# A change to a kernel

A Trainium2 kernel in raw Bass. Each change is traced through the code before it is run; then its result is given, and at the end why.

## The inputs

From the reference program:

~~~python
D_MODEL = 1024
BATCH = 1
SEQ = 256
DEPTH = 1
DEC_BATCH = 8
DEC_SEQ = 4
PAST_LEN = 2048
PAGE_SIZE = 128
D_MIX = D_MODEL
W_RWKV = D_MIX // 2
N_R = 64
H_R = W_RWKV // N_R
LORA_W = D_MODEL // 16
LORA_A = D_MODEL // 16
LORA_G = D_MODEL // 8
R_PROJ = 3 * W_RWKV + LORA_W + LORA_A + LORA_G
GN_EPS = 64e-5
W_GDN = D_MIX - W_RWKV
D_G = 128
H_G = W_GDN // D_G
GDN_CONV_DIM = 3 * W_GDN
CONV_W = 4
G_PROJ = GDN_CONV_DIM + W_GDN + 2 * H_G
P_TOT = R_PROJ + G_PROJ
GDN_CHUNK = 64
N_MEM = 256
H_X = 4
D_X = D_MODEL // H_X
N_EXPERTS = 32
TOP_K = 4
D_FF = D_MODEL
SWIGLU_LIMIT = 7.0
SWIGLU_ALPHA = 1.702
MOE_BLOCK = 128
RMS_EPS = 1e-6
kernel_name = 'hymba_rwkv7_gdn_memx_moe_step'
F32 = jnp.float32
~~~

The reference program's inputs, by name, type and shape:

~~~text
x_prompt: float32 [1, 256, 1024]
x_sample: float32 [8, 4, 1024]
mem_prompt: float32 [1, 256, 1024]
state_rwkv: float32 [1, 8, 8, 64, 64]
state_rwkv_shift: float32 [1, 8, 1792]
state_gdn: float32 [1, 8, 4, 128, 128]
state_gdn_conv: float32 [1, 8, 3, 1536]
cache_mem_k: float32 [1, 8, 256, 4, 256]
cache_mem_v: float32 [1, 8, 256, 4, 256]
norm_mix: float32 [1, 1024]
w_in: float32 [1, 1024, 3848]
mu_shift: float32 [1, 1792]
w0: float32 [1, 512]
w2_decay: float32 [1, 64, 512]
a0: float32 [1, 512]
a2_iclr: float32 [1, 64, 512]
g2_gate: float32 [1, 128, 512]
k_k: float32 [1, 512]
k_a: float32 [1, 512]
r_k: float32 [1, 8, 64]
lnx_w: float32 [1, 512]
lnx_b: float32 [1, 512]
conv_w: float32 [1, 4, 1536]
a_log: float32 [1, 4]
dt_bias: float32 [1, 4]
gdn_norm_w: float32 [1, 128]
w_out: float32 [1, 1024, 1024]
norm_cross: float32 [1, 1024]
norm_mem: float32 [1, 1024]
wq_x: float32 [1, 1024, 1024]
wk_x: float32 [1, 1024, 1024]
wv_x: float32 [1, 1024, 1024]
wo_x: float32 [1, 1024, 1024]
norm_ffn: float32 [1, 1024]
router_w: float32 [1, 1024, 32]
router_b: float32 [1, 32]
w1_e: float32 [1, 32, 1024, 2048]
b1_e: float32 [1, 32, 2048]
w2_e: float32 [1, 32, 1024, 1024]
b2_e: float32 [1, 32, 1024]
final_norm: float32 [1024]
~~~

## The kernel

This version passes the check below. Parts that the changes do not touch are left out, as marked.

~~~python
from contextlib import ExitStack
import concourse.bass as bass
from concourse import mybir
F32 = mybir.dt.float32
I32 = mybir.dt.int32
ALU = mybir.AluOpType
ACT = mybir.ActivationFunctionType
AXX = mybir.AxisListType.X
P = 128
D = 1024
KC = D // P
TP, NB, TS = 256, 8, 4
NS = NB * TS
T = TP + NS
TILES = [(0, P), (P, P), (TP, NS)]
HR, NR = 8, 64
HG, DG = 4, 128
PAIRS = HR * NR // P
# ... lines 19 to 25 left out
CR = 64
NCR = TP // CR
RW = 1 + TP + NB * (1 + TS)
GW = CW - 1 + TP + NB * (CW - 1 + TS)
NM = 256
# ... lines 31 to 40 left out
        self.sem, self.n = sem, 0
# ... lines 42 to 67 left out
        ps = outer.enter_context(nc.psum_tensor("ps", [P, 8, 512], F32))
        ident = sb(outer, "ident", [P, P])
# ... lines 70 to 85 left out
        sem = semaphores(self.nc, self.outer, "ah")
# ... lines 87 to 133 left out
def mix_heads(nc, a, out, ahead, sb, ps, ident, ones, x, g8, eps, m, st):
# ... lines 135 to 150 left out
    m.plast = sb(st, "plast", [P, PAIRS, NCR + NB])
    m.be = sb(st, "be", [P, NCR * PAIRS, CR])
    m.ka = sb(st, "ka", [P, NCR * PAIRS, CR])
    m.ar = sb(st, "ar", [P, NCR * PAIRS, 2, CR])
# ... lines 155 to 157 left out
    m.v_c = sb(st, "v_c", [P, 18, NR])
    m.xm = sb(st, "xm", [P, R_TILES, T])
    m.qk = m.xm[:, 0:8, :].rearrange("p (j h) t -> p j h t", j=2)
# ... lines 161 to 187 left out
WC = CW - 1 + TP + NB * (CW - 1 + TS)
# ... lines 189 to 191 left out
        self.kind, self.i, self.group, self.at, self.n = kind, i, group, at, n
# ... lines 193 to 196 left out
        at = 0
# ... lines 198 to 209 left out
def front(nc, a, out, sb, ps, ident, ones, x, g8, eps, m):
    with ExitStack() as st:
        sem = semaphores(nc, st, "in")
        lvl, tri, tr64, tr4, stri, head64, blk4, bm4 = m.lvl, m.tri, m.tr64, m.tr4, m.stri, m.head64, m.blk4, m.bm4
        vec, sc, xm = m.vec, m.sc, m.xm
# ... lines 215 to 218 left out
        vrow = sb(st, "vrow", [V_ROWS, P])
        rc = sb(st, "rc", [P, R_PROJ + CONV])
        row = rc[0:1 + NB, 0:R_PROJ]
        prev, cvr, shr = rc[0:NS, 0:R_PROJ], rc[0:NB * NJ, 0:CONV], rc[NB * NJ:NS, 0:R_PROJ]
        h_tm = m.kvb[:, 0:3 * D].rearrange("p (i d) -> p i d", i=3)
        memx = rc[:, 0:2 * D].rearrange("p (i d) -> p i d", i=2)
        junk = m.hTm[:, :, :].rearrange("p c n -> p (c n)").rearrange("p (i n) -> p i n", i=2)
        stat = m.stat
        sprev = sb(st, "sprev", [P, R_TILES, NB])
        cprev = sb(st, "cprev", [P, C_TILES, NB * NJ])
        last = sb(st, "last", [P, R_TILES, 1 + NB])
        lastc = sb(st, "lastc", [P, C_TILES, (1 + NB) * NJ])
        ba = sb(st, "ba", [P, T])
        w2x = sb(st, "w2x", [65, HR * NR])
        a2 = sb(st, "a2", [P, HR * NR])
        g2 = sb(st, "g2", [P, HR * NR])
        dtb = sb(st, "dtb", [P, 2, HG])
        x_in = [sem(f"x_in{i}") for i in range(3)]
        vec_in, mix_in, small_in, tail_in = sem("vec_in"), sem("mix_in"), sem("small_in"), sem("tail_in")
        x_sq, x_root, x_h, x_turned, cleared = (sem(n) for n in ("x_sq", "x_root", "x_h", "x_turned", "cleared"))
        x_kept_by = [sem("x_kept_v"), sem("x_kept_a")]
        x_chain = Count(sem("x_chain"))
        w_in = [sem(f"w_in{i}") for i in range(NG)]
        masks = Count(sem("masks"))
        cols, seq = pieces()
        w_view = a["w_in"][0].rearrange("(p c) n -> p c n", c=KC)
        def load_w(eng, g):
            c0, n = cols[g]
            eng.dma_start(wst[g % NG][:, :, 0:n], w_view[:, :, c0:c0 + n]).then_inc(w_in[g % NG], 16)
        pr = sb(st, "pr", [P, 4, RW])
        pg = sb(st, "pg", [P, 4, GW])
        dif = sb(st, "dif", [P, 2, RW - 1])
        thx = sb(st, "thx", [65, T])
        sg = sb(st, "sg", [P, T])
        wl = sb(st, "wl", [P, 3, HR * NR])
        rkc = sb(st, "rkc", [P, PAIRS])
        v_s = sb(st, "v_s", [P, 2, 2, 2 * NS])
        cwh = sb(st, "cwh", [P, 48])
        gm = sb(st, "gm", [P, HG * NB])
        nrm = sb(st, "nrm", [P, 2, WC])
        once = sb(st, "once", [P, NS])
        first = sb(st, "first", [P, 2, P])
        rw3 = sb(st, "rw3", [P, 3 * PAIRS * T])
        pc, px, pi, av, kk, tmp = (part[:, j * PAIRS * T:(j + 1) * PAIRS * T].rearrange("p (q t) -> p q t", q=PAIRS)
                                   for part in (m.kvb, rw3) for j in range(3))
        cv = m.kvb[:, 0:C_TILES * WC].rearrange("p (i w) -> p i w", i=C_TILES)
# ... lines 265 to 270 stand in the diff
            return ap.rearrange(axis, b=NB)
        prj, ev, pads, mixed, convd = (sem(n) for n in ("prj", "ev", "pads", "mixed", "convd"))
        turned, turned_ok = sem("turned"), sem("turned_ok")
        th_ready, z_done, z_t, wl_ready = (sem(n) for n in ("th", "z", "z_t", "wl"))
        a_done, a_t, sq_ready, ss_done, root, sg_t = (sem(n) for n in ("a", "a_t", "sq", "ss", "root", "sg_t"))
        g_done, gate_ok, cs_done, p_ready, kk_done, k_ok = (sem(n) for n in ("g", "gate", "cs", "p", "kk", "k"))
        rkk, bonus, bonus_used, ka_ok = (sem(n) for n in ("rkk", "bonus", "bonus_used", "ka_ok"))
        v_turned, v_kept, v_spread = sem("v_turned"), sem("v_kept"), sem("v_spread")
        rows_t, moved, stored = sem("rows_t"), sem("moved"), sem("stored")
        bt, x_ok, ex, ln, gs, gc, gm_ok, egc = (sem(n) for n in ("bt", "x", "ex", "ln", "gs", "gc", "gm", "egc"))
        th_v, sq, sqd, gss, groot, inv_ok, spread, n_ok, zth = (
            sem(n) for n in ("th_v", "gsq", "sqd", "gss", "groot", "inv_ok", "spread", "n_ok", "zth"))
        mem_in, mem_sq, mem_root, mem_h, mem_t, mem_ok = (
            sem(f"mem_{n}") for n in ("in", "sq", "root", "h", "turned", "ok"))
        d, z = Count(sem("dve_chain")), Count(sem("zeroed"))
        with nc.Block() as block:
            @block.sync
            def _(sp):
                xp = a["x_prompt"][0].rearrange("(i p) d -> i p d", p=P)
                for i in range(2):
                    sp.dma_start(x[:, i, :], xp[i]).then_inc(x_in[i], 16)
                sp.dma_start(x[:NS, 2, :], a["x_sample"].rearrange("b t d -> (b t) d")).then_inc(x_in[2], 16)
                load_w(sp, 0)
                sp.dma_start(g8[:, 0, :], a["norm_mix"][0].rearrange("(p c) -> p c", c=KC)).then_inc(mix_in, 16)
                rows = [("mu_shift", V_MU, 14), ("a0", V_A0, 4), ("k_k", V_KK, 4), ("k_a", V_KA, 4),
                        ("r_k", V_RK, 4), ("lnx_w", V_LW, 4), ("lnx_b", V_LB, 4), ("conv_w", V_CW, 48),
                        ("gdn_norm_w", V_GN, 1)]
                for name, r0, n in rows:
                    src = a[name][0]
                    src = (src.rearrange("h n -> (h n)") if name == "r_k" else
                           src.rearrange("w n -> (w n)") if name == "conv_w" else src)
                    sp.dma_start(vrow[r0:r0 + n, :], src.rearrange("(r p) -> r p", p=P)).then_inc(vec_in, 16)
                sp.dma_start(cvr, a["state_gdn_conv"][0].rearrange("b j n -> (b j) n")).then_inc(vec_in, 16)
                sp.wait_ge(cleared, 1)
                sp.dma_start(shr, a["state_rwkv_shift"][0]).then_inc(vec_in, 16)
                load_w(sp, 1)
                for i, n in ((1, "norm_cross"), (2, "norm_mem"), (3, "norm_ffn")):
                    sp.dma_start(g8[:, i, :], a[n][0].rearrange("(p c) -> p c", c=KC)).then_inc(small_in, 16)
                load_w(sp, 2)
                sp.dma_start(w2x[0:64, :], a["w2_decay"][0]).then_inc(tail_in, 16)
                sp.dma_start(w2x[64:65, :], a["w0"]).then_inc(tail_in, 16)
                sp.dma_start(a2[64:P, :], a["a2_iclr"][0]).then_inc(tail_in, 16)
                sp.dma_start(g2[:, :], a["g2_gate"][0]).then_inc(tail_in, 16)
                sp.dma_start(dtb[:, 0, :], a["dt_bias"][0].partition_broadcast(P)).then_inc(tail_in, 16)
                sp.dma_start(dtb[:, 1, :], a["a_log"][0].partition_broadcast(P)).then_inc(tail_in, 16)
                sp.wait_ge(turned, 2)
                sp.dma_start(memx, a["mem_prompt"][0].rearrange("(i p) d -> p i d", p=P)).then_inc(mem_in, 16)
# ... lines 318 to 323 stand in the diff
                sp.wait_ge(prj, 1 + max(t for t, q in enumerate(seq) if q.group == 13))
                for p in range(PAIRS):
                    for h in range(2):
                        sp.dma_start(m.stage_c[NR * h:NR * h + NR, p],
                                     a["state_rwkv"][0, :, 2 * p + h].rearrange("b v k -> v b k")).then_inc(m.stage_in, 16)
                sp.wait_ge(prj, 1 + max(t for t, q in enumerate(seq) if q.group == 14))
                m.kv.load(sp, 0)
                sp.wait_ge(stored, 32)
            @block.gpsimd
            def _(pool):
                def keep(ap, pattern, base, cm):
                    masks.step(pool, nc.gpsimd.affine_select(ap, ap, pattern, ALU.is_ge, 0.0, base, cm))
                masks.step(pool, nc.gpsimd.memset(eps[:, 0:1], RMS_EPS))
                masks.step(pool, nc.gpsimd.memset(eps[:, 1:2], GN_EPS))
                masks.step(pool, nc.gpsimd.memset(ident[:], 1.0))
                masks.step(pool, nc.gpsimd.affine_select(ident[:], ident[:], [[-1, P]], ALU.is_equal, 0.0, 0, 1))
                nc.gpsimd.memset(rc[0:NS, CONV:R_PROJ], 0.0).then_inc(cleared, 1)
                nc.gpsimd.memset(pr[:, :, 0:1], 0.0).then_inc(pads, 1)
                pool.wait_ge(pads, 1)
                nc.gpsimd.memset(pg[:, :, 0:NJ], 0.0).then_inc(pads, 1)
                pool.wait_ge(pads, 2)
                nc.gpsimd.memset(thx[64:65, :], 1.0).then_inc(pads, 1)
                pool.wait_ge(pads, 3)
                for ap in (ones[:], blk4[:], tri[:], stri[:], tr64[:, :, :], tr4[:, :, :], bm4[:, :, :]):
                    masks.step(pool, nc.gpsimd.memset(ap, 1.0))
                for ap in (lvl[:, :, :], head64[:]):
                    masks.step(pool, nc.gpsimd.memset(ap, 0.0))
                keep(tri[:], [[1, P]], 0, -1)
                keep(stri[:], [[1, P]], -1, -1)
                for mk in (tr64, tr4):
                    keep(mk[:, 0, :], [[1, P]], -1, -1)
                    keep(mk[:, 1, :], [[1, P]], 0, -1)
                keep(tr64[:, :, 64:], [[0, 2], [0, 64]], -64, 1)
                for j in range(2):
                    v = tr4[:, j, :].rearrange("p (b t) -> p b t", t=TS)
                    keep(v, [[-TS, P // TS], [0, TS]], 0, 1)
                v = blk4[:].rearrange("p (b t) -> p b t", t=TS)
                keep(v, [[-TS, P // TS], [0, TS]], 0, 1)
                keep(v, [[TS, P // TS], [0, TS]], TS - 1, -1)
                keep(bm4[:, :, :], [[-32, 4], [-4, NB]], 0, 1)
                keep(bm4[:, :, :], [[32, 4], [4, NB]], 3, -1)
                for j in range(2):
                    masks.step(pool, nc.gpsimd.memset(head64[64 * j:64 * j + 64, 64 * j:64 * j + 64], 1.0))
                for lv in range(7):
                    B = 1 << lv
                    v = lvl[:, lv, :].rearrange("p (j h b) -> p j h b", h=2, b=B)[:, :, 1, :]
# ... lines 370 to 375 left out
                pool.wait_ge(p_ready, 3 * 4 + 3)
                pool.wait_ge(k_ok, 1)
                nc.gpsimd.tensor_tensor(m.ka[:, :, :].rearrange("r (c p) t -> r p c t", p=PAIRS),
                                        xk[:, :, 0:TP].rearrange("r p (c t) -> r p c t", t=CR),
                                        pi[:, :, 0:TP].rearrange("r p (c t) -> r p c t", t=CR), ALU.mult).then_inc(ka_ok, 1)
# ... lines 381 to 386 left out
            def _(pe):
# ... lines 388 to 431 left out
                def rate():
                    pe.wait_ge(turned_ok, 3)
                    for p in pairs:
                        if p == 3:
                            pe.wait_ge(z_t, 1)
                        nc.tensor.matmul(ps[:, p, 0:T], a2[64:P, p * P:(p + 1) * P], xm[64:P, 12, :], start=True,
                                         stop=True).then_inc(a_done, 1)
                def key_squares():
                    pe.wait_ge(masks.sem, masks.n)
                    pe.wait_ge(sq_ready, 1)
                    for p, b in enumerate((4, 5, 0, 1)):
                        pe.wait_ge(*((z_t, 3) if p < 2 else (a_t, p - 1)))
                        nc.tensor.matmul(ps[:, b, 0:T], head64[:], tmp[:, p, :], start=True, stop=True).then_inc(ss_done, 1)
                def gates():
                    pe.wait_ge(sg_t, 1)
                    for p in pairs:
                        pe.wait_ge(*((a_t, p + 3) if p < 2 else (root, p - 1)))
                        nc.tensor.matmul(ps[:, 2 + p, 0:T], g2[:, p * P:(p + 1) * P], sg[:, :], start=True,
                                         stop=True).then_inc(g_done, 1)
                def decay_sums():
                    pe.wait_ge(wl_ready, 3)
                    pe.wait_ge(root, 4)
                    for p in pairs:
                        if p >= 2:
                            pe.wait_ge(gate_ok, p - 1)
                        for i in range(2):
                            ins = nc.tensor.matmul(ps[:, p, 256 * i:256 * i + 256], wl[:, i, p * P:(p + 1) * P],
                                                   tr64[:, :, :], start=True, stop=True)
                        ins.then_inc(cs_done, 1)
                    pe.wait_ge(gate_ok, 3)
                    for p in pairs:
                        ins = nc.tensor.matmul(ps[:, 4, 64 * p:64 * p + 64], wl[:NS, 2, p * P:(p + 1) * P],
                                               tr4[:NS, :, 0:NS], start=True, stop=True)
                    ins.then_inc(cs_done, 1)
                def bonuses():
                    for p, b in enumerate((5, 0, 1, 2)):
                        pe.wait_ge(*((p_ready, 3 * p) if p else (gate_ok, 4)))
                        pe.wait_ge(rkk, p + 1)
                        nc.tensor.matmul(ps[:, b, 0:T], head64[:], tmp[:, p, :], start=True, stop=True).then_inc(bonus, 1)
                def turn_ba():
                    pe.wait_ge(ev, 15)
                    pe.wait_ge(p_ready, 12)
                    for i in range(2):
                        nc.tensor.matmul(ps[:, 3, 8 * i:8 * i + 8], ba[:, P * i:P * i + P], once[:, 0:8], start=True, stop=True)
                    for h in range(HG):
# ... lines 477 to 493 stand in the diff
                    for p in pairs:
                        r = slice(64 * (p % 2), 64 * (p % 2) + 64)
                        ins = nc.tensor.matmul(ps[r, 0, (p // 2) * P:(p // 2) * P + P], v_s[:, p // 2, p % 2, :], ident[:],
                                               start=True, stop=True)
                    ins.then_inc(v_turned, 1)
                def gate_sums():
                    pe.wait_ge(gs, 1)
                    nc.tensor.matmul(ps[:, 3, 0:8], tri[:], sc[:, S_G, 0:8], start=True, stop=True)
                    nc.tensor.matmul(ps[:, 3, 8:9], tr4[:, 1, :], sc[:, S_G, 8:9], start=True, stop=True)
                    nc.tensor.matmul(ps[:, 3, 16:24], ones[:], sc[:, S_G, 0:8], start=True, stop=True)
                    nc.tensor.matmul(ps[:, 3, 24:25], blk4[:], sc[:, S_G, 8:9], start=True, stop=True)
                    nc.tensor.matmul(ps[:, 3, 32:64], ones[:], gm[:, :], start=True, stop=True).then_inc(gc, 1)
# ... lines 506 to 512 stand in the diff
                    ins.then_inc(rows_t, 1)
                def turn_memory(half):
                    pe.wait_ge(mem_h, 2)
                    pe.wait_ge(*((bonus_used, 4), (mem_ok, 1))[half])
                    for c in range(4 * half, 4 * half + 4):
                        for i in range(2):
                            at = NM * (c % 2) + P * i
# ... lines 520 to 526 stand in the diff
                                               start=True, stop=True, tile_position=(0, NS * i))
                    ins.then_inc(gss, 1)
                def spread_norms(g):
                    pe.wait_ge(inv_ok, g + 1)
                    pe.wait_ge(*((moved, 1), (n_ok, 1))[g])
                    pe.wait_ge(gm_ok, 1)
                    for i in range(HG):
                        r = slice(NS * i, NS * i + NS)
                        ins = nc.tensor.matmul(ps[:, 1 + i, 0:WV], first[r, g, :], nrm[r, g, 0:WV], start=True, stop=True,
                                               tile_position=(NS * i, 0))
                    ins.then_inc(spread, 1)
                def turn_conv_rows():
                    pe.wait_ge(ev, 27)
                    pe.wait_ge(n_ok, 2)
                    for i in range(C_TILES):
                        ins = nc.tensor.transpose(
                            ps[:(1 + NB) * NJ, 1 + i // 4, P * (i % 4):P * (i % 4) + P], lastc[:, i, :], ident[:])
                        if i % 4 == 3:
                            ins.then_inc(rows_t, 1)
                pe.wait_ge(masks.sem, 4)
                idle_products(14)
                turn_x()
                for t in range(len(seq)):
                    project(t)
                    if t == 0:
                        turn_inputs()
                    elif t == 3:
                        decay()
                    elif t == 5:
                        rate()
                    elif t == 7:
                        key_squares()
                    elif t == 9:
                        gates()
                    elif t == 11:
                        decay_sums()
                    elif t == 14:
# ... lines 564 to 571 stand in the diff
                    elif t == 18:
                        gate_sums()
                    elif t == 19:
                        turn_memory(1)
                    elif t == 21:
                        turn_rows()
                    elif t == 23:
                        norms(0, 0)
                    elif t == 26:
                        spread_norms(0)
                        norms(1, 5)
                    elif t == 29:
                        spread_norms(1)
                turn_conv_rows()
            @block.scalar
            def _(act):
                def empty(t):
                    q, b = seq[t], 6 + t % 2
                    act.wait_ge(prj, t + 1)
                    src = ps[:q.n, b, 0:T]
                    if q.kind == "r":
                        if t >= 4:
                            act.wait_ge(mixed, t - 3)
                        v = samples(pr[:, t % 4, 1 + TP:])
                        nc.scalar.copy(pr[:, t % 4, 1:1 + TP], src[:, 0:TP])
                        nc.scalar.copy(v[:, :, 1:], samples(src[:, TP:]))
                        nc.scalar.copy(v[:, :, 0], sprev[:, q.i, :])
                        nc.scalar.copy(last[:, q.i, :], src[:, TP - 1::TS]).then_inc(ev, 1)
                    elif q.kind == "ba":
                        nc.scalar.copy(ba[:, :], ps[:, b, 0:T]).then_inc(ev, 1)
                    elif q.kind == "c":
                        if t >= 19:
                            act.wait_ge(convd, (t - 19) // 2 + 1)
                        s = (t - 15) % 4
                        v = samples(pg[:, s, NJ + TP:])
                        nc.scalar.copy(pg[:, s, NJ:NJ + TP], src[:, 0:TP])
                        nc.scalar.copy(v[:, :, NJ:], samples(src[:, TP:]))
                        nc.scalar.copy(v[:, :, 0:NJ], samples(cprev[:, q.i, :]))
                        nc.scalar.copy(lastc[:, q.i, :].rearrange("p (k j) -> p k j", j=NJ),
                                       src[:, TP - TS:].rearrange("p (k u) -> p k u", u=TS)[:, :, 1:]).then_inc(ev, 1)
                    else:
                        nc.scalar.activation(m.zt[:, q.i, :], src, ACT.Copy, scale=0.5).then_inc(ev, 1)
                def exps(p):
                    act.wait_ge(kk_done, 1)
                    act.wait_ge(cs_done, p + 1)
                    v = ps[:, p, :].rearrange("p (i j t) -> p i j t", i=2, j=2)
                    for dst, j, s in ((px, 0, 1.0), (pc, 1, 1.0), (pi, 1, -1.0)):
                        nc.scalar.activation(dst[:, p, 0:TP].rearrange("p (i t) -> p i t", i=2), v[:, :, j, :],
                                             ACT.Exp, scale=s).then_inc(p_ready, 1)
# ... lines 621 to 635 left out
                for t in range(len(seq)):
                    empty(t)
                    if t == 2:
                        act.wait_ge(mixed, 2)
# ... lines 640 to 650 left out
                    elif t == 6:
                        act.wait_ge(sq_ready, 1)
                        for p in pairs:
# ... lines 654 to 664 left out
                    elif t == 10:
                        for p in pairs:
# ... lines 667 to 671 left out
                    elif t == 14:
                        act.wait_ge(cs_done, 5)
                        v = ps[:, 4, 0:256].rearrange("p (q j t) -> p q j t", q=4, j=2)
                        for dst, j, s in ((px, 0, 1.0), (pc, 1, 1.0), (pi, 1, -1.0)):
                            nc.scalar.activation(dst[:, :, TP:], v[:, :, j, :], ACT.Exp, scale=s).then_inc(p_ready, 1)
                        act.wait_ge(mixed, 14)
                        act.wait_ge(z.sem, 4)
                        for h in range(2):
                            r = slice(64 * h, 64 * h + 64)
                            ins = nc.scalar.copy(v_s[r, :, :, NS * h:NS * h + NS],
                                                 xv[r, :, TP:].rearrange("p (i j) t -> p i j t", i=2))
# ... lines 683 to 708 left out
                    elif t == 22:
# ... lines 710 to 715 left out
                        ins.then_inc(moved, 1)
# ... lines 717 to 739 left out
                ins.then_inc(moved, 1)
            @block.vector
            def _(dve):
                def mix(t):
                    i, s = seq[t].i, t % 4
                    dve.wait_ge(ev, t + 1)
                    d.step(dve, nc.vector.tensor_tensor(dif[:, t % 2, :], pr[:, s, 0:RW - 1], pr[:, s, 1:], ALU.subtract))
                    mu = vec[:, V_MU + i:V_MU + i + 1]
                    nc.vector.scalar_tensor_tensor(xm[:, i, 0:TP], dif[:, t % 2, 0:TP], mu, pr[:, s, 1:1 + TP],
                                                   ALU.mult, ALU.add)
                    nc.vector.scalar_tensor_tensor(samples(xm[:, i, TP:]), samples(dif[:, t % 2, TP:])[:, :, 1:], mu,
                                                   samples(pr[:, s, 1 + TP:])[:, :, 1:], ALU.mult, ALU.add).then_inc(mixed, 1)
# ... lines 752 to 770 left out
                def two(src):
                    return src[:, :, 0:TP], src[:, :, TP + NJ:].rearrange("p h (b u) -> p h b u", b=NB)[:, :, :, 0:TS]
                def normalise(g, dst, tiles):
                    dve.wait_ge(spread, g + 1)
                    src, by = two(cv[:, tiles, :]), two(ps[:, 1:5, 0:WC])
                    to = dst[:, :, 0:TP], dst[:, :, TP:].rearrange("p h (b u) -> p h b u", b=NB)
                    for j in range(2):
                        ins = nc.vector.tensor_tensor(to[j], src[j], by[j], ALU.mult)
                    ins.then_inc(n_ok, 1)
                def products(which):
                    for name, j, f0, f1 in which:
                        big = {"ar": m.ar[:, :, j, :], "be": m.be[:, :, :]}[name]
                        v0, v1 = (f[:, :, 0:TP].rearrange("r p (c t) -> r p c t", t=CR) for f in (f0, f1))
# ... lines 784 to 821 left out
                for t in range(2, 6):
                    mix(t)
                    p = t - 2
                    dve.wait_ge(mixed, t + 1)
# ... lines 826 to 843 left out
                for p in pairs:
                    ins = nc.vector.tensor_scalar(tmp[:, p, :], av[:, p, :], 1.0, vec[:, V_KA + p:V_KA + p + 1],
                                                  ALU.subtract, ALU.mult)
                d.step(dve, ins)
                mix(9)
                dve.wait_ge(kk_done, 1)
                d.step(dve, nc.vector.scalar_tensor_tensor(xk, tmp[:, :, :], 1.0, xk, ALU.add, ALU.mult))
                for p in pairs:
                    nc.vector.scalar_tensor_tensor(tmp[:, p, :], xr[:, p, :], vec[:, V_RK + p:V_RK + p + 1],
                                                   xk[:, p, :], ALU.mult, ALU.mult).then_inc(rkk, 1)
                nc.vector.tensor_tensor(av[:, :, :], kk[:, :, :], av[:, :, :], ALU.mult).then_inc(k_ok, 1)
                for t in range(10, 14):
                    mix(t)
                    if t < 12:
                        i = t - 10
                        dve.wait_ge(mem_root, i + 1)
                        d.step(dve, nc.vector.reciprocal(stat[:, i, 2:3], stat[:, i, 1:2]))
                        nc.vector.tensor_scalar(memx[:, i, :], memx[:, i, :], stat[:, i, 2:3], None,
                                                ALU.mult).then_inc(mem_h, 1)
                dve.wait_ge(masks.sem, masks.n)
                nc.vector.tensor_reduce(m.bmask[:], bm4[:, :, :].rearrange("p m b -> p b m"), AXX, ALU.add)
                for h in range(2):
                    r = slice(NR * h, NR * h + NR)
                    nc.vector.tensor_copy(m.lv64[r, :, :], lvl[r, 0:6, r])
                    nc.vector.tensor_copy(m.tr64h[r, :, :], tr64[r, :, r])
                    nc.vector.tensor_copy(m.id64[r, :], ident[r, r])
                dve.wait_ge(k_ok, 1)
                dve.wait_ge(p_ready, 3 * 4 + 3)
                dve.wait_ge(z.sem, 4)
                products((("ar", 0, px, kk), ("be", 0, av, pi), ("ar", 1, pc, xr)))
                nc.vector.tensor_copy(m.plast[:, :, 0:NCR], pc[:, :, CR - 1:TP:CR])
                nc.vector.tensor_copy(m.plast[:, :, NCR:], pc[:, :, TP + TS - 1::TS])
                dve.wait_ge(mixed, 14)
                for p, b in enumerate((5, 0, 1, 2)):
                    dve.wait_ge(bonus, p + 1)
                    nc.vector.tensor_tensor(m.bv[:, p, :], ps[:, b, 0:T], xv[:, p, :], ALU.mult).then_inc(bonus_used, 1)
                dve.wait_ge(bt, 1)
                for j, rw in ((0, S_BE), (1, S_X)):
                    nc.vector.tensor_copy(sc[:, rw, 0:8].rearrange("p (i h) -> p i h", i=2),
                                          ps[:, 3, 0:16].rearrange("p (i j h) -> p i j h", i=2, j=2)[:, :, j, :])
                    for h in range(HG):
                        r = slice(NS * h, NS * h + NS)
                        ins = nc.vector.tensor_copy(sc[r, rw, 8:9], ps[r, 3, 16 + 4 * j + h:17 + 4 * j + h])
                d.step(dve, ins)
                d.step(dve, nc.vector.tensor_tensor(sc[:, S_X, :], sc[:, S_X, :], sc[:, S_DT, :], ALU.add))
                d.step(dve, nc.vector.tensor_scalar(sc[:, S_Y, :], sc[:, S_X, :], -1.0, None, ALU.mult))
# ... lines 890 to 899 stand in the diff
                nc.vector.tensor_scalar(sc[:, S_BE, :], sc[:, S_BE, :], 0.5, 0.5, ALU.mult, ALU.add)
                d.step(dve, nc.vector.scalar_tensor_tensor(sc[:, S_G, :], sc[:, S_X, :], -1.0, sc[:, S_AL, :],
# ... lines 902 to 908 stand in the diff
                        "p (i v) -> p i v", i=2)[:, :, NR * h:NR * h + NR])
                ins.then_inc(v_kept, 1)
                convolve(1)
                dve.wait_ge(gc, 1)
                nc.vector.tensor_copy(sc[:, S_GC, :], ps[:, 3, 0:9])
                nc.vector.tensor_copy(m.glb[:, :], ps[:, 3, 32:64])
                d.step(dve, nc.vector.tensor_copy(sc[:, S_GL, :], ps[:, 3, 16:25]))
                nc.vector.tensor_tensor(sc[:, S_KT, :], sc[:, S_GL, :], sc[:, S_GC, :], ALU.subtract).then_inc(gm_ok, 1)
                convolve(2)
                silu(0, k_t)
                convolve(3)
                dve.wait_ge(egc, 2)
# ... lines 921 to 926 stand in the diff
                normalise(0, m.qk[:, 0], k_t)
                dve.wait_ge(groot, 2)
                nc.vector.reciprocal(nrm[:, 1, 0:WV], nrm[:, 1, 0:WV]).then_inc(inv_ok, 1)
                dve.wait_ge(th_v, 3)
                nc.vector.scalar_tensor_tensor(m.gv[:, :, 0:TP], th[0][:, :, 0:TP], 1.0, cv[:, v_t, 0:TP], ALU.add,
                                               ALU.mult)
                for h in range(HG):
                    by, src = (samples(ap[:, TP + NJ:])[:, :, 0:TS] for ap in (th[0][:, h, :], cv[:, 8 + h, :]))
                    nc.vector.scalar_tensor_tensor(samples(m.gv[:, h, TP:]), by, 1.0, src, ALU.add, ALU.mult)
                normalise(1, m.qk[:, 1], q_t)
                for k, tiles in enumerate((slice(0, 3), slice(3, 4))):
                    dve.wait_ge(zth, k + 1)
                    nc.vector.scalar_tensor_tensor(m.zt[:, tiles, :], thz[:, tiles], 1.0, m.zt[:, tiles, :], ALU.add,
                                                   ALU.mult)
def over(ap, n, at=1):
    v = ap.unsqueeze(at)
    shape = list(v.shape)
    shape[at] = n
    return v.broadcast_to(shape)
class Inversion:
    def __init__(self, nc, ps, ident, m, sem, flats, own, mb, gmx, tinv, tinvg):
        NGR, U, LV = 3, 8, 6
        low, high = slice(0, NR), slice(NR, P)
        ct, tt, xt = [flats[4], flats[5], own[0]], own[1:4], flats[0:3]
        ct, tt, xt, (gd, tg) = ([v.rearrange("p (u t) -> p u t", u=U) for v in w] for w in (ct, tt, xt, own[4:6]))
        at = [mb[:, 0:U, 0, :], mb[:, U:2 * U, 0, :], gd]
        tr = [tinv[:, 0:U, :], tinv[:, U:2 * U, :], tg]
        gd_ok, cut, init, c_ok, tg_ok = sem("gd"), sem("cut"), sem("init"), sem("c_ok"), sem("tg_ok")
        t_ok = [sem(f"t_ok{g}") for g in range(NGR)]
        x_done, x_ok = [sem(f"x_done{g}") for g in range(NGR)], [sem(f"x_ok{g}") for g in range(NGR)]
        z_done, z_ok = [sem(f"z_done{g}") for g in range(NGR)], [sem(f"z_ok{g}") for g in range(NGR)]
        n_done, n_ok, p_done, p_ok, q_done = (sem(n) for n in ("n_done", "n_ok", "p_done", "p_ok", "q_done"))
        row = (2, 0, 1)
        steps = [(lv, g) for lv in range(1, LV) for g in row]
        order = [(kind, lv, g) for lv in range(1, LV) for kind in "XZ" for g in row]
        emptied = {"X": x_ok, "Z": z_ok}
        bank = {q: (i + 7) % 8 for i, q in enumerate(order)}
        n_bank, p_bank, q_bank = (bank[q] for q in (("X", LV - 1, 2), ("Z", LV - 2, 1), ("Z", LV - 2, 0)))
        def blocks(ap):
            return ap.rearrange("p (u t) -> p u t", u=U)
        def out_of(q):
            return blocks(ps[:, bank[q], :])
        def begin_cuts(pool, mb_ok, rows_done):
            for k, (lv, g) in enumerate(steps):
                if lv > 1:
# ... lines 972 to 1059 left out
class MemoryKV:
    NW = 2
    def __init__(self, nc, a, a_out, w, sem, ident, ps, hTm, kT, vtm):
        self.nc, self.ident, self.ps, self.hTm, self.kT, self.vtm = nc, ident, ps, hTm, kT, vtm
# ... lines 1064 to 1069 left out
        self.src = [a[n][0].rearrange("(p c) n -> p c n", c=KC) for n in ("wk_x", "wv_x")]
# ... lines 1071 to 1073 left out
    def load(self, sp, n):
# ... lines 1075 to 1077 left out
        sp.dma_start(self.w[:, n % self.NW], self.src[n // HX][:, :, DX * (n % HX):DX * (n % HX) + DX]).then_inc(
# ... lines 1079 to 1112 left out
def sample_step(nc, a, out, sb, ps, ident, ones, m):
    with ExitStack() as st:
        sem = semaphores(nc, st, "sa")
# ... lines 1116 to 1139 left out
        vc = m.v_c[:, 16:18, :]
# ... lines 1141 to 1152 left out
        with nc.Block() as block:
# ... lines 1154 to 1303 left out
            def _(dve):
                nc.vector.tensor_copy(gvs[:, :].rearrange("p (h t) -> p h t", h=HG), m.gv[:, :, TP:])
                nc.vector.tensor_copy(ks_c[:, :, :].rearrange("p j (h t) -> p j h t", h=HG),
                                      m.qk[:, :, :, TP:]).then_inc(ks_ok, 1)
# ... lines 1308 to 1332 left out
                for ap, src in ((arm[0], m.ar_s[:, 0].rearrange("p j q t -> p (j q t)")),
                                (arm[1], m.ar_s[:, 1].rearrange("p j q t -> p (j q t)")),
                                (ksm, ks_c[:, :, :].rearrange("p j t -> p (j t)"))):
                    nc.vector.tensor_copy(
                        ap.rearrange("p (b s) -> p b s", s=260)[:, :, 0:256].rearrange(
                            "p b (c u) -> p b c u", u=NS)[:, :, :, 0:TS],
                        src.rearrange("p (c b t) -> p b c t", c=8, b=NB)).then_inc(picked, 1)
# ... lines 1340 to 1377 left out
                nc.vector.tensor_tensor(mst[:, :, :, :], mst[:, :, :, :], over(m.plast[:, :, NCR:], NR, 3),
# ... lines 1379 to 1416 left out
def prompt_chunks(nc, out, sb, ps, ident, ones, m):
    with ExitStack() as st:
        sem = semaphores(nc, st, "pc")
        NU, NG = NCR * PAIRS, 2 * HG
# ... lines 1421 to 1426 left out
        tinv = sst_flat[:, 0:NU * CR].rearrange("p (u t) -> p u t", u=NU)
        tinvg = sst_flat[:, NU * CR:NU * CR + NG * P].rearrange("p (u t) -> p u t", u=NG)
# ... lines 1429 to 1439 left out
        order = ([("kt", 0), ("kt", 1), ("vt", 0), ("vt", 1)] + [("mb", c) for c in range(2)]
                 + [("row", 0), ("row", 1)] + [("gm", i, h) for i in range(2) for h in range(2)]
                 + [("mb", c) for c in range(2, NCR)] + [("mk", c) for c in range(NCR)]
# ... lines 1443 to 1456 left out
        def products(pe):
            for i, q in enumerate(order):
# ... lines 1459 to 1470 left out
                elif q[0] in ("kt", "vt"):
                    src = m.qk[:, 0] if q[0] == "kt" else m.gv
                    for h in range(HG):
                        ins = nc.tensor.transpose(ps[:, b, P * h:P * h + P], src[:, h, P * q[1]:P * q[1] + P],
# ... lines 1475 to 1481 left out
                elif q[0] == "gm":
                    t = slice(P * q[1], P * q[1] + P)
                    for j in range(2):
                        h = 2 * q[2] + j
                        ins = nc.tensor.matmul(ps[:, b, 256 * j:256 * j + 256].rearrange(
                            "p (j t) -> p j t", j=2), m.qk[:, 0, h, t], m.qk[:, :, h, t], start=True, stop=True)
# ... lines 1488 to 1588 left out
        def scan_r(c):
            u0 = PAIRS * c
            each_head(lambda p: ([(ps[:, 0, cols[p]], m.ar[:, u0 + p, 0, :], ms[:, c % 2, p, :])] if c else []) + [
                (ps[:, 0, cols[p]], mk[:, u0 + p, 0, :], m.v_c[:, u0 + p, :])], r_done)
# ... lines 1593 to 1595 left out
        def scan_w(pe, i):
            if i:
                pe.wait_ge(r0_ok, 1)
            src = r0 if i else vt
            each(lambda h: [(ps[:, 6, P * h:P * h + P], tinvg[:, 4 * i + h, :], src[:, h, :])], w_done)
        def scan_my(pe, c):
# ... lines 1602 to 1605 left out
            each_head(lambda p: [(ps[:, 3, cols[p]], ka_tm[:, u0 + p, :], m.v_c[:, u0 + p, :]),
                                 (ps[:, 3, cols[p]], be_tm[:, u0 + p, :], un[:, p, :])], m_done)
            each_head(lambda p: ([(ps[:, 2, cols[p]], m.ar[:, u0 + p, 1, :], ms[:, c % 2, p, :])] if c else []) + [
                (ps[:, 2, cols[p]], mk[:, u0 + p, 1, :], m.v_c[:, u0 + p, :]),
# ... lines 1610 to 1622 left out
        with nc.Block() as block:
# ... lines 1624 to 1636 left out
            def _(pe):
# ... lines 1638 to 1648 left out
                for c in range(1, NCR):
# ... lines 1650 to 1652 left out
                    if c == 2:
                        pe.wait_ge(s_ok, 1)
                        for j, b in ((0, 4), (1, 5)):
                            for h in range(HG):
                                ins = nc.tensor.matmul(ps[:, b, P * h:P * h + P], m.qk[:, j, h, P:2 * P], ss[:, h, :],
# ... lines 1658 to 1673 left out
                pe.wait_ge(m_ok, NCR)
                for p in range(PAIRS):
                    for r in heads:
                        ins = nc.tensor.matmul(ps[r, 5, NR * p:NR * p + NR], ms[r, NCR % 2, p, :], ident[r, r],
# ... lines 1678 to 1680 left out
            def _(act):
# ... lines 1682 to 1685 left out
                for c in range(NCR):
# ... lines 1687 to 1700 left out
            def _(dve):
# ... lines 1702 to 1705 left out
                for c in range(NCR):
# ... lines 1707 to 1742 left out
def read_out(nc, out, sb, ps, ident, eps, m, ahead):
    with ExitStack() as st:
        sem = semaphores(nc, st, "ro")
# ... lines 1746 to 1754 left out
        with nc.Block() as block:
# ... lines 1756 to 1781 left out
            def _(dve):
# ... lines 1783 to 1804 left out
                def scaled(r, p, cols, src):
                    return nc.vector.tensor_scalar(yT[r, p, cols], src, m.vec[r, V_LW + p:V_LW + p + 1],
# ... lines 1807 to 1828 left out
            def _(pe):
# ... lines 1830 to 1832 left out
                for p in range(PAIRS):
                    for c in range(NCR):
                        for h in range(2):
                            r = slice(64 * h, 64 * h + 64)
                            ins = nc.tensor.matmul(ps[r, p, CR * c:CR * c + CR], y[r, PAIRS * c + p, :], ident[r, r],
# ... lines 1838 to 1849 left out
def attention(nc, a, out, ahead, sb, ps, ident, ones, x, g8, stat, eps, m):
    with ExitStack() as st:
        sem = semaphores(nc, st, "at")
        oT = ahead.oT = sb(ahead.outer, "oT", [P, KC, T])
        with ExitStack() as s0:
# ... lines 1855 to 1864 left out
            with ExitStack() as s1:
# ... lines 1866 to 1877 left out
                with nc.Block() as block:
# ... lines 1879 to 1980 left out
                    def _(dve):
# ... lines 1982 to 1986 left out
                        def keep(i, cs, done):
                            t0, n = TILES[i]
                            dve.wait_ge(turned[i], cs)
                            src = ps[:, 7, 0:NS * cs] if i == 2 else ps[:, 2 * i, 0:n * cs]
                            nc.vector.tensor_tensor(hT[:, 0:cs, t0:t0 + n], src.rearrange("p (c t) -> p c t", c=cs),
# ... lines 1992 to 2009 left out
def attend(nc, sb, ps, ident, qT, kT, v, oT, rstd, hT, qm, cache):
    with ExitStack() as st:
        sem = semaphores(nc, st, "ax")
        pr = sb(st, "probs", [P, 8, NM])
# ... lines 2014 to 2027 left out
        with nc.Block() as block:
# ... lines 2029 to 2040 left out
            def _(pe):
# ... lines 2042 to 2080 left out
                for h in range(HX):
                    pe.wait_ge(n_ok, h + 1)
                    for mt in range(2):
                        for i in range(2):
                            ins = nc.tensor.transpose(ps[:, h, NM * mt + P * i:NM * mt + P * i + P],
                                                      pr[:, 2 * h + i, P * mt:P * mt + P], ident[:])
# ... lines 2087 to 2126 left out
            def _(dve):
# ... lines 2128 to 2134 left out
                def divide(h):
                    dve.wait_ge(e_ok, 2 * h + 2)
                    ch.step(dve, nc.vector.reciprocal(mx[:, 2, 2 * h:2 * h + 2], mx[:, 1, 2 * h:2 * h + 2]))
                    nc.vector.tensor_tensor(pr[:, 2 * h:2 * h + 2, :], pr[:, 2 * h:2 * h + 2, :],
# ... lines 2139 to 2178 left out
            def _(act):
                def power(h):
                    act.wait_ge(mx_ok, h + 1)
                    for u in (2 * h, 2 * h + 1):
                        nc.scalar.activation(pr[:, u, :], ps[:, h, NM * (u % 2):NM * (u % 2) + NM], ACT.Exp,
# ... lines 2184 to 2204 left out
        sem = semaphores(nc, st, "ca")
# ... lines 2206 to 2230 left out
def experts(nc, a, out, ahead, sb, ps, ident, ones, x, g8, stat, eps):
    with ExitStack() as st:
        sem = semaphores(nc, st, "mo")
# ... lines 2234 to 2338 left out
        with ExitStack() as rt:
# ... lines 2340 to 2381 left out
            with nc.Block() as block:
# ... lines 2383 to 2743 left out
                def _(act):
                    def root(i, src, bias):
                        nc.scalar.activation(rstd[:, i:i + 1], src, ACT.Sqrt, bias=bias, scale=1.0 / D).then_inc(root_ok, 1)
# ... lines 2747 to 2842 left out
                def _(dve):
# ... lines 2844 to 2904 left out
                    def logit(i, src):
                        return nc.vector.scalar_tensor_tensor(lg[:, i, :], src, rstd[:, i:i + 1], rb, ALU.mult, ALU.add)
# ... lines 2907 to 3060 left out
    arrays, ins, outs = {}, {}, []
# ... lines 3062 to 3064 left out
        ins[name] = nc.dram_tensor(f"in_{name}_dram", arr.shape, _mybir.dt.from_np(arr.dtype),
                                   kind="ExternalInput").ap()
# ... lines 3067 to 3071 left out
~~~

## The check

Each version is built for the chip and then run in the instruction-level simulator with its race detector on. The run must end, and the outputs must be finite and agree with the reference within bounds. A version can fail by a data race, a semaphore race, a deadlock, NaN or inf, wrong values, a read of memory that it has not written, or a refusal by the build. The simulator fills memory that was never written with NaN and refuses most reads of bytes that still belong to an earlier tile.

## Change 1, to the kernel above

~~~diff
--- before.py
+++ after.py
@@ -265,6 +265,8 @@
         th = [rw3[:, j * HG * WC:(j + 1) * HG * WC].rearrange("p (i w) -> p i w", i=HG) for j in range(2)]
         thz = rw3[:, HG * WC:HG * WC + HG * T].rearrange("p (i t) -> p i t", i=HG)
         xr, xk, xv = (xm[:, 4 * j:4 * j + 4, :] for j in range(3))
+        v_sw = pr[:, :, :].rearrange("p s w -> p (s w)")[:, 0:PAIRS * TP].rearrange("p (c q d) -> p c q d", c=NCR, q=PAIRS)
+        vs_in = sem("vs_in")
         pairs = range(PAIRS)
         q_t, k_t, v_t = slice(0, 4), slice(4, 8), slice(8, 12)
         def samples(ap, axis="p (b u) -> p b u"):
@@ -318,6 +320,15 @@
                 for g in range(NG, len(cols)):
                     sp.wait_ge(prj, 1 + max(t for t, q in enumerate(seq) if q.group == g - NG))
                     load_w(sp, g)
+                    if 10 <= g < 10 + PAIRS:
+                        p = g - 10
+                        sp.wait_ge(mixed, 14)
+                        for h in range(2):
+                            for i in range(2):
+                                for j in range(2):
+                                    to, at = (slice(NR * h + NS * q, NR * h + NS * q + NS) for q in (j, i))
+                                    src = xv[at, p, 0:TP].rearrange("d (c j t) -> d j c t", c=NCR, j=2)[:, j]
+                                    sp.dma_start(v_sw[to, :, p, NS * i:NS * i + NS], src).then_inc(vs_in, 16)
                 sp.wait_ge(moved, 1)
                 sp.dma_start(out[3][0], row[0:1, :]).then_inc(stored, 16)
                 sp.dma_start(out[9][0], row[1:1 + NB, :]).then_inc(stored, 16)
@@ -477,17 +488,6 @@
                         ins = nc.tensor.matmul(ps[NS * h:NS * h + NS, 3, 16:24], ba[:, TP:T], once[:, 0:8],
                                                start=True, stop=True, tile_position=(0, NS * h))
                     ins.then_inc(bt, 1)
-                def turn_v():
-                    pe.wait_ge(mixed, 14)
-                    for half in range(2):
-                        pe.wait_ge(*((p_ready, 15), (bonus_used, 1))[half])
-                        for u in range(8 * half, 8 * half + 8):
-                            c, p = u // PAIRS, u % PAIRS
-                            for h in range(2):
-                                r = slice(64 * h, 64 * h + 64)
-                                ins = nc.tensor.matmul(ps[r, 4 + half, NR * (u % 8):NR * (u % 8) + NR],
-                                                       xv[r, p, c * CR:c * CR + CR], ident[r, r], start=True, stop=True)
-                        ins.then_inc(v_turned, 1)
                 def turn_sample_v():
                     pe.wait_ge(v_spread, 1)
                     pe.wait_ge(bonus_used, 2)
@@ -506,7 +506,7 @@
                 def turn_rows():
                     pe.wait_ge(ev, 14)
                     pe.wait_ge(mem_ok, 2)
-                    pe.wait_ge(v_kept, 2)
+                    pe.wait_ge(v_kept, 1)
                     for i in range(R_TILES):
                         ins = nc.tensor.transpose(ps[:1 + NB, (1, 2, 4, 5)[i // 4], P * (i % 4):P * (i % 4) + P],
                                                   last[:, i, :], ident[:])
@@ -520,7 +520,7 @@
                             ins = nc.tensor.transpose(ps[:, 1 + c % 4 // 2, at:at + P], memx[:, i, c::KC], ident[:])
                     ins.then_inc(mem_t, 1)
                 def norms(g, b):
-                    pe.wait_ge(*((v_kept, 3), (moved, 1))[g])
+                    pe.wait_ge(*((v_kept, 1), (moved, 1))[g])
                     pe.wait_ge(sqd, g + 1)
                     for i in range(HG):
                         ins = nc.tensor.matmul(ps[NS * i:NS * i + NS, b, 0:WV], ones[:, 0:NS], th[g][:, i, 0:WV],
@@ -564,8 +564,6 @@
                         bonuses()
                     elif t == 15:
                         turn_ba()
-                    elif t == 16:
-                        turn_v()
                     elif t == 17:
                         turn_sample_v()
                         turn_memory(0)
@@ -890,10 +888,6 @@
                 nc.vector.tensor_tensor(sc[:, S_Y, :], sc[:, S_X, :], sc[:, S_Y, :], ALU.max).then_inc(x_ok, 1)
                 dve.wait_ge(ka_ok, 3)
                 convolve(0)
-                for half in range(2):
-                    dve.wait_ge(v_turned, half + 1)
-                    nc.vector.tensor_copy(m.v_c[:, 8 * half:8 * half + 8, :].rearrange("p u v -> p (u v)"),
-                                          ps[:, 4 + half, :]).then_inc(v_kept, 1)
                 dve.wait_ge(ln, 1)
                 d.step(dve, nc.vector.tensor_scalar(sc[:, S_X, :], sc[:, S_X, :], 0.0, None, ALU.max))
                 d.step(dve, nc.vector.tensor_tensor(sc[:, S_X, :], sc[:, S_X, :], sc[:, S_U, :], ALU.add))
@@ -902,7 +896,7 @@
                                                            ALU.mult, ALU.mult))
                 nc.vector.tensor_scalar(gm[:, :], bm4[:, :, :].rearrange("p m b -> p (m b)"), sc[:, S_G, 8:9], None,
                                         ALU.mult).then_inc(gs, 1)
-                dve.wait_ge(v_turned, 3)
+                dve.wait_ge(v_turned, 1)
                 for q in range(4):
                     r, h = slice(NS * q, NS * q + NS), q % 2
                     ins = nc.vector.tensor_copy(m.v_c[r, 16:18, :], ps[r, 0, 0:256].rearrange(
@@ -921,6 +915,10 @@
                 nc.vector.tensor_scalar(sc[:, S_NEG, :], sc[:, S_EG, :], -1.0, None, ALU.mult)
                 silu(1, q_t)
                 convolve(4)
+                dve.wait_ge(vs_in, 16 * 8 * PAIRS)
+                for half in range(2):
+                    nc.vector.transpose(m.v_c[:, 8 * half:8 * half + 8, :].rearrange("p u v -> p (u v)"),
+                                        v_sw[:, 2 * half:2 * half + 2].rearrange("p c q d -> p (c q d)"))
                 dve.wait_ge(groot, 1)
                 nc.vector.reciprocal(nrm[:, 0, 0:WV], nrm[:, 0, 0:WV]).then_inc(inv_ok, 1)
                 convolve(5)
~~~

### Trace

1. The diff, hunk by hunk.
 (a) Adds `v_sw`, a view of the first 1024 floats per partition of `pr`, as [P, c=4, q=4, d=64], and the semaphore `vs_in`.
 (b) In the sync weight loop, for g = 10..13, adds a wait on `mixed` 14 and eight DMAs per p from `xv` to `v_sw`.
 (c) Removes `turn_v`: PE matmuls into banks 4 and 5, two increments of `v_turned`, and waits on `mixed`, `p_ready` 15, `bonus_used` 1.
 (d) `turn_rows` waits for `v_kept` 1 instead of 2.
 (e) `norms(0)` waits for `v_kept` 1 instead of 3.
 (f) Removes the call at t == 16.
 (g) Removes the two vector copies out of banks 4 and 5, with two increments of `v_kept`.
 (h) The sample copy waits for `v_turned` 1 instead of 3.
 (i) After `convolve(4)`, adds a wait for `vs_in` 512 and two `nc.vector.transpose` into `m.v_c[:, 0:16]`.

2. Shape and size of `v_sw`. RW = 1 + 256 + 8*5 = 297, and four slots give 1188 floats. PAIRS * TP = 1024, so the slice fits, and d = 1024/16 = 64. The view spans parts of all four slots, so every mix of `pr` must be over before the first DMA. No new space is taken.

3. Are the old accesses of `pr` finished? `mix(t)` reads `pr[:, s, ...]` and its last instruction increments `mixed`; mixes 0 to 13 give 14. The scalar writes of tile t precede `ev`, which `mix(t)` awaits, and kinds after t = 13 write `ba`, `pg` or `m.zt`. So `sp.wait_ge(mixed, 14)` stands behind every printed read and write. The Pool memset of column 0 feeds the mixes that read it. The bodies of `convolve` and `silu` are left out, so a late use of `pr` there cannot be checked.

4. Is the source complete? `xv` is `xm` tiles 8 to 11, written by mixes 10 to 13. The same wait covers them. Later printed writes to `xm` go to `m.qk`, which is tiles 0 to 7, and to `m.gv`, which is `xv` itself; vector issues the writes to `m.gv` after its wait for `vs_in` 512, so `xv` is not overwritten while the DMAs read it.

5. The DMA patterns, by hand. For h = 0, i = 0, j = 1, p = 0: `to` = 32..63, `at` = 0..31. The source `"d (c j t) -> d j c t"` with j picked is [32, 4, 32] at offsets 64c + 32 + t. The destination `v_sw[32:64, :, 0, 0:32]` is [32, 4, 32] too. For h = 1, i = 1, j = 0, p = 3: `to` = 64..95, `at` = 96..127, destination columns 32..63. Partitions are carried by dim 0 alone, and later dims stay inside the row, as the Trainium skill's DMA page requires. Runs are 32 floats; both sides are float32, so the sync queue needs no cast. The destinations tile the whole of `v_sw`: two h, two j and two i cover 128 partitions by 64 columns for each p.

6. Is the result the same matrix? The old code gave v_c[64h + tok, 4c + p, d] = xv[64h + d, p, 64c + tok]. The DMAs give v_sw[64h + 32j + r, c, p, 32i + t] = xv[64h + 32i + r, p, 64c + 32j + t]. The Trainium skill's VectorE page says the transpose makes a grid of independently transposed 32x32 blocks, so row r and column t swap inside each block. The output is v_c[64h + 32j + t, 4c + p, 32i + r] with the same value: tok = 32j + t, d = 32i + r. They agree. Half 0 takes c = 0, 1, flat columns 0..511, to u = 0..7; half 1 takes c = 2, 3 to u = 8..15. Both operands are [128, 512] float32 in SBUF, multiples of 32, starting at partition 0. The skill's 2-byte limit belongs to the DMA transpose; for VectorE no such limit is stated, so legality here leans on the block rule.

7. Does `vs_in` reach 512? Eight DMAs of 16 per p, four p, make 512. That needs g = 10..13 in `range(NG, len(cols))`. The later `q.group == 14` inside `max(...)` needs a group 14, so `len(cols)` is at least 15. Three groups are loaded before the loop, so the loop starts at or near 3. The wait is for the total of all DMAs, so the skill's warning about shared DMA semaphores at intermediate counts does not bite. There is one waiter.

8. Can the SP wait on `mixed` 14 stop the machine? At g = 10 the weights of group 10 are already issued, so PE can project well past t = 13 (fourteen r tiles come first). Mix 13 needs `ev` 14 and `mem_root` 2, and `memx` is loaded before this loop. Nothing printed makes mix 13 depend on group 11. The producer of `mem_root` is left out.

9. Can the vector wait on `vs_in` close a cycle? SP reaches g = 13 after group 10 has been projected. c tiles are t = 15..26 and z tiles come after, so group 10 of about two tiles each is near t = 20. `empty(20)` needs `convd` (20-19)//2 + 1 = 1, and even t = 26 needs 4. Vector has issued `convolve(0)` to `convolve(4)` before the new wait, and `gs`, `gm_ok` and the sample copy as well. PE meets `inv_ok` 1 first in `spread_norms(0)` after project(26). Thus SP gets past g = 13 without anything behind the vector wait.

10. Waits that went with the removed PE block. `v_turned` now has one increment, from `turn_sample_v`, and its printed waiter asks for 1. `v_kept` has one, from the sample copy; the waiters ask for 1. An unseen waiter asking for more cannot be ruled out from the print.
 Bank 4 was last written by `decay_sums` and read by scalar under `p_ready` 15. `turn_rows` reaches it through `v_kept` 1, and vector waited `p_ready` 15 before `products`, so the order is transitive. Bank 5 last held the first bonus, read by vector under `bonus_used` 1, before that same `v_kept`. Bank 0 in `norms(0, 0)` holds the sample turn, emptied exactly by `v_kept` 1.
 `turn_sample_v` still waits for `v_spread` and `bonus_used` 2, which frees bank 0. Banks 1 and 2 in `turn_memory(0)` wait for `bonus_used` 4; bank 3 had `p_ready` 12 in `turn_ba`.

11. Neighbours of the transposes on vector. Before them stands `convolve(4)`, after them `reciprocal(nrm)`; neither shares bytes with `v_sw` or `m.v_c[:, 0:16]` in the printed code. Each transpose has one input. The sample rows 16:18 of `m.v_c` are separate. The readers of rows 0 to 15, `scan_r` and `scan_my`, are in `prompt_chunks`, a later Block, so the later write is in time.

12. Weighing. No fault appears on the printed lines: counts, banks, layout and coverage all agree. The riskiest new access is the DMA write into `pr`, closed by `sp.wait_ge(mixed, 14)`, with its read closed by `dve.wait_ge(vs_in, 16 * 8 * PAIRS)`. The remaining doubt is the unseen use of `pr`, `v_kept` or `v_turned`. The forecast is that the version passes.

Verdict before the run: it passes the check (chance of passing: 83 in 100).

### Result

The version passed the check. It also gave the right result on a Trainium2 chip.

## Why change 1 passed

A near version failed with a data race:

~~~text
RaceCondition: Single-core race (core 0)
READ(xm) without proper synchronization with prior op WRITE(xm) that updates in_vs_in to 16, but this READ only waited on in_vs_in >= 0. The prior op is SDMA packets on HWDGE queue of SP (qSPDynamicHW) engines 0,1,2,3,4,5,6,7,8,9,10,11,12,13,14,15 (#36 on engine 0).
Prior Instruction I-99 :  SP DMACopy wait:S[in_mixed]>=14 out=[dt.float32@xm_set+1152:[[4032, 32], [256, 4], [1, 32]]] in=[dt.float32@xm_set+2304:[[4032, 32], [64, 4], [1, 32]]] queue=qSPDynamicHW mode=Copy oob_is_err=True cce_op=AluOpType.bypass single_packet=False ant_dge_precooked=False  update:S[in_vs_in]+=16
[cut]
~~~

From that version to this one (the hunks that bear on the fault; 5 others are left out):

~~~diff
--- before.py
+++ after.py
@@ -266,5 +266,5 @@
         thz = rw3[:, HG * WC:HG * WC + HG * T].rearrange("p (i t) -> p i t", i=HG)
         xr, xk, xv = (xm[:, 4 * j:4 * j + 4, :] for j in range(3))
-        v_sw = m.qk[:, 1].rearrange("p h t -> p (h t)")[:, 0:PAIRS * TP].rearrange("p (c q d) -> p c q d", c=NCR, q=PAIRS)
+        v_sw = pr[:, :, :].rearrange("p s w -> p (s w)")[:, 0:PAIRS * TP].rearrange("p (c q d) -> p c q d", c=NCR, q=PAIRS)
         vs_in = sem("vs_in")
         pairs = range(PAIRS)
~~~

The weak place is where the DMAs put the swapped V before the transpose. That buffer must have no reader left once `sp.wait_ge(mixed, 14)` passes. In this version `v_sw` is a view of `pr`. Its printed readers are the mixes, each ending with `.then_inc(mixed, 1)`, and every scalar write of `pr` precedes an `ev` that a mix waits for. The fourteenth increment therefore closes all printed use. The reading side is closed by `dve.wait_ge(vs_in, 16 * 8 * PAIRS)`, 512, the full total.

The near version put `v_sw` in `m.qk[:, 1]`, which is tiles 4 to 7 of `xm`, the same bytes as `xk`. Its message names a write at `xm_set+1152`, which is 4 × 288, the start of tile 4, and a read of `xm` that waited on no `vs_in`. The DMA had waited only for `in_mixed` >= 14. The reader is cut from the message. It is likely the Pool product into `m.ka`, which reads `xk` after `k_ok` and `p_ready` and increments `ka_ok`; `mixed` does not count that reader. The printed vector reads of `xk` are issued before mix 13.

The rule comes from the message: a DMA write and another engine's read of the same bytes need proper synchronization between them. The code decides which readers `mixed` covers.

The trace in hindsight. Step 3 decided it: `mixed` 14 stands behind every printed read and write of `pr`. The `xv` source of step 4 is kept from later writes by the same wait for `vs_in` 512: vector writes `m.gv`, the same tiles 8 to 11, only after it. Steps 6 and 7 also recount correctly: the block swap gives the old matrix, and 32 DMAs of 16 make 512. Step 9 placed group 10 "near t = 20" by a guess, since `pieces` is left out; steps 3 and 11 rested on the unseen `convolve` and `silu`, and step 10 on unseen waiters of `v_kept` and `v_turned`. The pass shows that none of these did harm in the simulator, though it does not place group 10, and the right result on the chip supports the float32 32x32 transpose that step 6 could argue only from the block rule.

To carry over. When a DMA reuses a live buffer as scratch, list every engine that still reads those bytes under any alias, and check that a wait or a barrier ahead of the DMA covers each of those readers and not only the writers.
